# A change to a kernel

A Trainium2 kernel in Tile. Each change is traced through the code before it is run; then its result is given, and at the end why.

## The inputs

From the reference program:

~~~python
D_MODEL = 1024
BATCH = 1
SEQ = 512
DEPTH = 2
GRID_W = 64
HEAD_DIM = 64
Q_BLOCK = 128
ROPE_THETA = 10000.0
EPS = 1e-6
A_HEADS = 8
A_KV_HEADS = 2
B_HEADS = 8
B_Q_RANK = 384
B_KV_RANK = 256
B_NOPE = 64
B_ROPE = 32
B_V = 64
C_HEADS = 16
C_WIN_ROWS = 8
C_WIN_COLS = 16
D_FF = 4 * D_MODEL
A_Q = A_HEADS * HEAD_DIM
A_KV = A_KV_HEADS * HEAD_DIM
EVEN_SPLITS = (A_Q, A_Q + A_KV, A_Q + 2 * A_KV, A_Q + 2 * A_KV + B_Q_RANK,
               A_Q + 2 * A_KV + B_Q_RANK + B_KV_RANK)
EVEN_IN = A_Q + 2 * A_KV + B_Q_RANK + B_KV_RANK + B_ROPE
MIX_WIDTH = A_HEADS * HEAD_DIM + B_HEADS * B_V
C_WIDTH = C_HEADS * HEAD_DIM
N_EVEN = (DEPTH + 1) // 2
N_ODD = DEPTH // 2
kernel_name = "hybrid_gqa_mla_natten_encoder"
_drawn_inputs = setup_inputs
def setup_inputs(seed: int = 0) -> dict:
    key = jax.random.key(seed)
    ks = jax.random.split(key, 20)
    def w(k, shape, fan_in):
        return jax.random.normal(k, shape, jnp.float32) * (fan_in ** -0.5)
    def gain(k, shape):
        return 1.0 + 0.05 * jax.random.normal(k, shape, jnp.float32)
    return {
        "x": jax.random.normal(ks[0], (BATCH, SEQ, D_MODEL), jnp.float32),
        "norm_mix": gain(ks[1], (DEPTH, D_MODEL)),
        "ev_w_in": w(ks[2], (N_EVEN, D_MODEL, EVEN_IN), D_MODEL),
        "ev_a_q_norm": gain(ks[3], (N_EVEN, HEAD_DIM)),
        "ev_a_k_norm": gain(ks[4], (N_EVEN, HEAD_DIM)),
        "ev_b_q_norm": gain(ks[5], (N_EVEN, B_Q_RANK)),
        "ev_b_w_uq": w(ks[6], (N_EVEN, B_Q_RANK, B_HEADS * (B_NOPE + B_ROPE)), B_Q_RANK),
        "ev_b_kv_norm": gain(ks[7], (N_EVEN, B_KV_RANK)),
        "ev_b_w_ukv": w(ks[8], (N_EVEN, B_KV_RANK, B_HEADS * (B_NOPE + B_V)), B_KV_RANK),
        "ev_w_out": w(ks[9], (N_EVEN, MIX_WIDTH, D_MODEL), MIX_WIDTH),
        "od_w_qkv": w(ks[10], (N_ODD, D_MODEL, 3 * C_WIDTH), D_MODEL),
        "od_rpb": 0.1 * jax.random.normal(ks[11], (N_ODD, C_HEADS, 2 * C_WIN_ROWS - 1, 2 * C_WIN_COLS - 1), jnp.float32),
        "od_w_out": w(ks[12], (N_ODD, C_WIDTH, D_MODEL), C_WIDTH),
        "norm_ffn": gain(ks[13], (DEPTH, D_MODEL)),
        "ffn_w_up": w(ks[14], (DEPTH, D_MODEL, D_FF), D_MODEL),
        "ffn_w_down": w(ks[15], (DEPTH, D_FF, D_MODEL), D_FF),
        "final_norm": gain(ks[16], (D_MODEL,)),
    }
def setup_inputs(seed=0):
    import zlib
    import numpy as np
    out = dict(_drawn_inputs(seed))
    spreads = {}
    factors = {'norm_mix': 3.628,
     'ev_a_q_norm': 8.0,
     'ev_a_k_norm': 8.0,
     'ev_b_q_norm': 8.0,
     'ev_b_kv_norm': 8.0,
     'od_rpb': 7.032}
    for name, (base, spread) in spreads.items():
        noise = np.random.default_rng([zlib.crc32(name.encode()), seed]).standard_normal(out[name].shape)
        drawn = base * np.exp(spread * noise) if base else spread * noise
        out[name] = __import__('jax').numpy.asarray(drawn.astype(out[name].dtype))
    for name, factor in factors.items():
        out[name] = (out[name] * factor).astype(out[name].dtype)
    return out
~~~

## The kernel

This version passes the check below. Parts that the changes do not touch are left out, as marked.

~~~python
import math
from contextlib import ExitStack
import concourse.bass as bass
import concourse.tile as tile
from concourse import mybir
from concourse._compat import with_exitstack
F32 = mybir.dt.float32
F32R = mybir.dt.float32r
I32 = mybir.dt.int32
AF = mybir.ActivationFunctionType
ALU = mybir.AluOpType
AX = mybir.AxisListType
PSUM = bass.MemoryType.PSUM
S = 512
D = 1024
P = 128
KD = D // P
# ... lines 18 to 28 left out
def encoder_kernel(ctx: ExitStack, tc: tile.TileContext, ins, out, dbg=None):
# ... lines 30 to 35 left out
    pp = ctx.enter_context(tc.tile_pool(name="pp", bufs=5))
# ... lines 37 to 68 left out
    def scratch(dt=F32):
        return scp.tile([P, 512], dt, tag="sc", name=nm("sc"))
# ... lines 71 to 89 left out
    hT = keep([P, KD, S], F32, "hT")
# ... lines 91 to 283 left out
    class Seven:
# ... lines 285 to 293 left out
        def sums(self, kp, raw, eng=POOL, held=lambda z: z):
            t = scratch() if eng is DVE else Slot(F32)
# ... lines 296 to 417 left out
            for js in (range(4), range(4, 8)):
                for k in (0, 1):
                    for j in js:
                        one(k, j)
                        yield MM3
            U[0].free()
            U[1].free()
            for k in range(2, nk - 2):
                for j in range(8):
                    one(k, j)
                    yield MM3
                U[k].free()
            for j in range(8):
                for k in (nk - 2, nk - 1):
                    one(k, j)
                    yield MM3
                if j < 5:
                    evac(j, banks[j])
            for j in range(5, 8):
                tc.keep_in_program_order(evac(j, banks[j]))
            U[nk - 2].free()
            U[nk - 1].free()
        return run()
    def three(n):
        return [mmb() for _ in range(n)]
    def tiles(c0, n):
        return [(c0 + o, min(P, n - o)) for o in range(0, n, P)]
    def dense(w, xk, col0, ncols, evac, k0=0):
        for _ in product(w, k0, xk, tiles(col0, ncols), evac):
            pass
    class Fill:
        def __init__(self):
            self.q, self.credit = [], 0.0
        def add(self, name, gen):
            self.q.append((name, gen))
        def step(self):
            try:
                self.credit -= next(self.q[0][1])
            except StopIteration:
                self.q.pop(0)
        def run(self, us):
            self.credit += us
            while self.q and self.credit > 0:
                self.step()
            if not self.q:
                self.credit = 0.0
        def until(self, name):
            while any(n == name for n, _ in self.q):
                self.step()
            self.credit = min(self.credit, 0.0)
    fill = Fill()
    def mm3(o, wh, wl, xh, xl, first, last):
        PE.matmul(o, wh, xh, start=first, stop=False)
        PE.matmul(o, wh, xl, start=False, stop=False)
        PE.matmul(o, wl, xh, start=False, stop=last)
    def split_g(src, g, dst):
        ACT.activation(dst[:, 0, :], src, AF.Copy, scale=g)
        soon(lambda: DVE.scalar_tensor_tensor(dst[:, 1, :], src, g, f32(dst[:, 0, :]), op0=ALU.mult,
                                              op1=ALU.subtract))
    def sumsq_acc(k, acc, eng=None):
        sq = acc if k == 0 else scratch()
        ACT.activation(sq, hT[:, k, :], AF.Square)
        if k:
            (eng or POOL).tensor_tensor(acc, acc, sq, op=ALU.add)
    def compact_r(acc, b=None):
        b = b or stb()
        for i in range(4):
            PE.matmul(b[:, i : i + 1], acc[:, i * P : (i + 1) * P], ones[:, 0:1], start=True, stop=True)
        return rsqrt(b[:, 0:4], 4, 1.0 / D)
    def bcast_cols(col_ap, nparts, bk):
        for i in range(4):
            PE.transpose(bk[0:nparts, i * P : (i + 1) * P], col_ap(i), ident)
    X = [Slot() for _ in range(KD)]
    acc = pp.tile([P, S], F32, tag="p", name=nm("acc"))
    def make_x(k):
        b = stb()
        for j in range(4):
            o = 256 * j + P * (k % 2)
            PE.transpose(b[:, j * P : (j + 1) * P], xq[k // 2].t[:, o : o + P], ident)
        order = lambda z: z.rearrange("p (c r) -> p c r", r=ROWS)
# ... lines 498 to 504 stand in the diff
        DVE.scalar_tensor_tensor(x3[:, 1], bt, g, f32(x3[:, 0]), op0=ALU.mult, op1=ALU.subtract)
        if k == KD - 1:
            tc.keep_in_program_order(DVE.tensor_tensor(acc, acc, sq, op=ALU.add))
# ... lines 508 to 515 stand in the diff
        sq = scratch()
        ACT.activation(sq, hT[:, 1, :], AF.Square)
        POOL.tensor_tensor(acc, acc, sq, op=ALU.add)
    XP = [s_.pair() for s_ in X]
    sw16 = [q ^ 16 for q in range(32)]
    sw8 = [q ^ 8 for q in range(32)]
    def rope(src, cos, sin, mask, n=P, far=False):
        sh = scratch()
        if far:
            q = mask[0]
            for b in range(0, n, q):
                SP.dma_start(sh[b : b + q, :], src[b ^ q : (b ^ q) + q, :])
        else:
            DVE.stream_shuffle(sh[0:n, :], src[0:n, :], mask)
        c = scratch()
        POOL.tensor_tensor(c[0:n, :], src[0:n, :], cos[0:n, :], op=ALU.mult)
        (POOL if far else DVE).tensor_tensor(sh[0:n, :], sh[0:n, :], sin[0:n, :], op=ALU.mult)
        if far:
            return c, sh
        DVE.tensor_tensor(c[0:n, :], c[0:n, :], sh[0:n, :], op=ALU.add)
        return c
    def stats_to_tok(bk, n, name):
        st = scratch()
        ACT.activation(st[0:n, :], bk[0:n, :], AF.Copy)
        tb = stb()
        for i in range(4):
            PE.transpose(tb[:, i * n : (i + 1) * n], st[0:n, i * P : (i + 1) * P], ident[0:n, 0:n])
        return tok_roots(tb, n, name)
    def tok_roots(tb, n, name):
        v = keep([P, 4 * n], F32, name)
        v3 = v.rearrange("p (i n) -> p i n", i=4)
        DVE.tensor_tensor(v3, tb[:, 0 : 4 * n].rearrange("p (i n) -> p i n", i=4),
                          r0sq.unsqueeze(2).to_broadcast([P, 4, n]), op=ALU.mult)
        y = rsqrt(v, 4 * n)
        DVE.tensor_tensor(v3, y.rearrange("p (i n) -> p i n", i=4),
                          r0.unsqueeze(2).to_broadcast([P, 4, n]), op=ALU.mult)
        return v3
    QA = []
    ind = keep([P, 50], F32R, "ind")
    DVE.tensor_copy(ind, cst[:, C_I1 : C_I1 + 50])
    def squares(src):
        sq, t = scratch(), Slot()
        ACT.activation(sq, src, AF.Square)
        ACT.activation(t.pair()[:, 0, :], src, AF.Square)
        low = lambda eng: eng.tensor_tensor(t.pair()[:, 1, :], sq, f32(t.pair()[:, 0, :]), op=ALU.subtract)
        return t, low
    def stat(t, idx, total, lhs, bk, n):
        for z in range(2):
            PE.matmul(bk[0:n, :], lhs, t.pair()[:, z, :], start=idx == 0 and z == 0, stop=idx == total - 1 and z == 1)
        t.free()
    def ind1(t):
        return ind[:, 10 * t : 10 * t + 10]
    def ind2(t):
        return cst[:, C_I2 + 2 * t : C_I2 + 2 * t + 2]
    QS = [Slot(F32) for _ in range(2)]
    def ev_q(t, b):
        hold[f"sq{t}"], low = squares(b)
        if t:
            low(POOL)
        else:
            hold["low"] = low
        ACT.activation(QS[t // 2].t[:, S * (t % 2) : S * (t % 2) + S], b, AF.Copy, scale=gT[:, 45:46])
    def rope_q(t):
        QA.append(Slot())
        hold["rope"] = rope(QS[t // 2].t[:, S * (t % 2) : S * (t % 2) + S], cosA, sinA, sw16, far=True)
    def first_q():
        QA.append(Slot())
        src = QS[0].t[:, 0:S]
        sh, c = scratch(), scratch()
        POOL.tensor_tensor(c, src, cosA, op=ALU.mult)
        yield
        DVE.stream_shuffle(sh, src, sw16)
        DVE.tensor_tensor(sh, sh, sinA, op=ALU.mult)
        DVE.tensor_tensor(c, c, sh, op=ALU.add)
        q = QA[0].pair()
        for e in range(2):
            ACT.activation(q[64 * e : 64 * e + 64, e, :], c[64 * e : 64 * e + 64, :], AF.Copy)
        yield
        for e in range(2):
            a, z = 64 * e, 64 * (1 - e)
            DVE.tensor_tensor(q[z : z + 64, e, :], c[a : a + 64, :], f32(q[a : a + 64, e, :]), op=ALU.subtract)
        yield
    def sum_q(t):
# ... lines 599 to 602 left out
        lo = scratch(F32R)
# ... lines 604 to 628 left out
    def keys(krot, rs):
        rx = scratch()
# ... lines 631 to 635 left out
        kn = scratch()
# ... lines 637 to 672 left out
    def stat2(z, t, last, b):
        if t == 0:
            sqs[z] = Slot(F32)
        sq = sqs[z].t
        if t == 0:
            ACT.activation(sq[:, 0:512], b, AF.Square)
        else:
            ACT.activation(sq[:, 512:1024], b, AF.Square)
            POOL.tensor_tensor(sq[:, 0:512], sq[:, 0:512], sq[:, 512:1024], op=ALU.add)
# ... lines 682 to 723 left out
    def ev_kr(b):
        kc, kl = scratch(), scratch()
# ... lines 726 to 785 left out
    def projB(g, last):
# ... lines 787 to 790 left out
        def q_part():
            CQ = [s_.pair() for s_ in cqS]
            banks = three(3)
            for m in (2, 0, 1):
# ... lines 795 to 798 left out
                if m == 2:
                    qc = scratch()
# ... lines 801 to 816 left out
        def k_part():
            CK = [s_.pair() for s_ in ckS]
            banks = three(2)
            for m in range(2):
# ... lines 821 to 824 left out
                kn = scratch()
# ... lines 826 to 867 left out
    def out_proj(w, k0, ok, cols, name):
        def ev(j, b):
            m = cols[j]
            DVE.tensor_tensor(hT[:, m, :], hT[:, m, :], b, op=ALU.add)
# ... lines 872 to 877 left out
    def fold(o, e):
        if e == 0:
            hold["pair"] = scratch()
        a, c, pair = 64 * e, scratch(), hold["pair"]
# ... lines 882 to 939 left out
        for x in late_t:
            transpose(*x)
            while late_v:
                values(*late_v.pop(0))
            fill.run(1.5)
    def heads_A():
        for h in range(8):
            t, e, kv = h // 2, h % 2, h // 4
            if e == 0 and t < 3:
                rope_q(t + 1)
            q, k = QA[t].pair(), KA[kv].pair()
            def done(i, t=t, e=e):
                if e == 1 and t < 3 and i == 0:
                    sum_q(t + 1)
                if i == 3 and e:
                    QA[t].free()
                    if t % 2:
                        KA[t // 2].free()
            yield dict(e=e, done=done, scale=lambda i, h=h: scA[h][:, i : i + 1],
                       passes=lambda i, q=q, k=k, e=e: [(q[:, e, i * P : (i + 1) * P], k[:, z, :]) for z in range(2)],
                       vlhs=lambda kt, kv=kv: VAv[:, kt, kv, :], after=VA.free if h == 7 else lambda: None)
    def heads_B(g):
        fill.until(f"v{g}")
        Q, K, V = (QKV[g][z] for z in "QKV")
        vv = [s_.t.rearrange("p (i h e) -> p i h e", i=2, h=4) for s_ in V]
        for j in range(4):
            q, k = Q[j].pair(), K[j].pair()
            def passes(i, q=q, k=k):
                ts = slice(i * P, (i + 1) * P)
                return [(q[0:96, 0, ts], k[0:96, 0, :]), (q[0:96, 1, ts], k[0:96, 0, :]),
                        (q[0:96, 0, ts], k[0:96, 1, :])]
            def done(i, j=j):
                if i == 3:
                    Q[j].free()
                    K[j].free()
            def after(j=j):
                if j == 3:
                    for s_ in V:
                        s_.free()
            yield dict(e=j % 2, done=done, after=after, scale=lambda i: hold["scB"][:, i : i + 1], passes=passes,
                       vlhs=lambda kt, j=j: vv[kt // 2][:, kt % 2, j, :])
    rate = {"A": 1.5, 0: 1.5, 1: 0.75}
    def all_heads():
        yield from heads_A()
        projB(1, True)
        yield from heads_B(0)
        yield from heads_B(1)
    count = [0]
    def step(h, i):
        n = count[0]
        count[0] += 1
        if n == 0:
            hold["stq"] = stb()
        if n < 3:
            stat(hold[f"sq{n + 1}"], n, 3, ind1(n + 1)[:, 2:8], hold["stq"], 6)
        if n == 3:
            scales(hold["stq"], 6, "rsQ", 2, 6)
        if n == 6:
            rotary_load()
        if n == 10:
            rotary_parts()
        if n == 35:
            ok = [s_.pair() for s_ in O]
            assert len(ok) == 4
            fill.add(*out_proj(w_out, 0, ok, [0, 1, 2], "out"))
            fill.add(*out_proj(w_out, 0, ok, [3, 4, 5], "out"))
            fill.add(*out_proj(w_out, 0, ok, [6, 7], "out"))
        fill.run(1.5)
    others = product(w_in, 0, XP, tiles(128, 384), lambda j, b: ev_q(j + 1, b), lambda n: [sbk(), sbk(), ob()])
    first_z = product(w_in, 0, XP, tiles(768, 384), ev_cq, three)
    fill.add("z", first_z)
    fill.add("z", product(w_in, 0, XP, tiles(1152, 256), ev_ckv, three, eng=POOL))
    fill.add("z", rotary_key())
    fill.add("z", spread())
    projB(0, False)
    def opening():
        for k in range(6):
            if k == 0:
                first_w(0, 0)
                make_x(1)
# ... lines 1020 to 1025 stand in the diff
                use_w(k, 0)
                make_x(k + 2)
                use_w(k, 1)
                use_w(k, 2)
            if k + 4 < KD:
                load_w(k + 4)
            if k + 3 < KD:
                split_w(k + 3)
            if k == 3:
                SP.dma_start(rpA.t, ins["cst"][:, C_ROPE : C_ROPE + 2 * S])
                preload(1)
            if k == 4:
                preload(2)
        weights(0, 0)
        SP.dma_start(rpB.t, ins["cst"][:, C_ROPE + 2 * S : C_ROPE + 4 * S])
        gp = stb()
        PE.transpose(gp[:, 0:31], gs.t[32:63, 0:P], ident[32:63, 32:63])
        DVE.tensor_copy(gT[:, 16:47], gp[:, 0:31])
        def last_rows(m):
            for k in (6, 7):
                use_w(k, m)
        last_rows(0)
        sqk, low_k = squares(banks[0])
        kg, sh, krot = scratch(), scratch(), Slot(F32)
        ACT.activation(kg, banks[0], AF.Copy, scale=gT[:, 46:47])
        DVE.tensor_copy(r0, compact_r(acc, sbk()))
        DVE.tensor_tensor(r0sq, r0, r0, op=ALU.mult)
        last_rows(2)
        ev_q(0, banks[2])
        low_k(DVE)
        hold["low"](DVE)
        last_rows(1)
        q0 = first_q()
        next(q0)
        va = ev_va(banks[1])
        for n, _ in enumerate(others):
            if n == 0:
                next(va)
                DVE.stream_shuffle(sh, kg, sw16)
                DVE.tensor_tensor(kg, kg, cosA, op=ALU.mult)
                DVE.tensor_tensor(sh, sh, sinA, op=ALU.mult)
                DVE.tensor_tensor(krot.t[:, 0:S], kg, sh, op=ALU.add)
            elif n == 2:
                st = stb()
                stat(sqk, 0, 2, ind1(1)[:, 0:4], st, 4)
            elif n == 3:
                stat(hold["sq0"], 1, 2, ind1(0)[:, 0:4], st, 4)
            elif n == 5:
                rs = scales(st, 4, "rsA", 0, 2)
                ka = keys(krot, rs[:, :, 2:4])
                next(ka)
            elif n == 7:
                next(va)
            elif n == 13:
                next(ka)
                next(q0)
                next(ka)
            elif n == 14:
                next(va)
                next(q0)
        for _ in range(3):
            next(first_z)
    with fixed_order():
        opening()
    for s_ in xq:
        s_.free()
    gs.free()
    attend(all_heads(), step)
    fill.until("out")
    ok = [s_.pair() for s_ in O[4:]]
    flip[0] = 1
    for c in range(2):
        out_proj(w_out, 4, ok, [4 * c + j for j in range(4)], None)
    for s_ in O:
        s_.free()
    O.clear()
    SIZES = (6, 8, 16, 2), (6, 8, 14, 4)
    def first_product(l):
        w = ins["ffn_w_up"][l]
        X = [Slot() for _ in range(KD)]
        acc = pp.tile([P, S], F32, tag="p", name=nm("acc"))
        for k in range(KD):
            split_g(hT[:, k, :], gffn(l, k), X[k].pair())
            sumsq_acc(k, acc, DVE if l or k > 4 else POOL)
# ... lines 1110 to 1114 left out
        def ev(j, b):
            U.append(Slot())
            t = scratch()
            DVE.scalar_tensor_tensor(t, b, 0.0, rb, op0=ALU.max, op1=ALU.mult)
            uu = scratch()
            ACT.activation(uu, t, AF.Square)
            split(uu, U[-1].pair())
        def norm():
            r = compact_r(acc)
# ... lines 1124 to 1128 left out
        def x_sums(kp):
            raw = Slot(F32)
            for z in range(2):
                k = 2 * kp + z
                DVE.scalar_tensor_tensor(raw.t[:, S * z : S * z + S], hT[:, k, :], gffn(l, k), rb, op0=ALU.mult,
# ... lines 1134 to 1137 left out
        def finish(w_, to):
            held(ACT.activation(w_.t, w_.t, AF.Relu))
            held(ACT.activation(w_.t, w_.t, AF.Square))
# ... lines 1141 to 1249 left out
    def mlp(l, last=None, then=lambda: None):
# ... lines 1251 to 1268 left out
        def ev(m, b):
            return DVE.tensor_tensor(hT[:, m, :], hT[:, m, :], b, op=ALU.add)
# ... lines 1271 to 1305 left out
        for m in range(4):
            if m == 1 and not last:
                hold["tables"].free()
            def evac(w_):
                h2 = hT[:, 2 * m : 2 * m + 2, :]
# ... lines 1311 to 1321 left out
    def rows_r1():
        r1 = keep([P, 4], F32, "r1")
        DVE.tensor_copy(r1, compact_r(acc))
# ... lines 1325 to 1333 left out
    def projC(t):
        def ev(j, b):
            d = PC[t]
            n_ = scratch()
# ... lines 1338 to 1361 left out
            else:
# ... lines 1363 to 1367 left out
                lo = scratch(F32R)
# ... lines 1369 to 1432 left out
    acc = pp.tile([P, S], F32, tag="p", name=nm("acc"))
    for k in range(KD):
        split_g(hT[:, k, :], gmix(1, k), X[k].pair())
# ... lines 1436 to 1545 left out
    for n in range(23):
        next(first)
        if n == 2:
            for k in range(KD):
                sumsq_acc(k, acc, DVE)
# ... lines 1551 to 1589 left out
    def last_mlp():
# ... lines 1591 to 1598 left out
        def squares(j, c, b, o=0, n=S):
            sq = scratch()
            i = 4 * c + j + (o > 0)
            return ACT.activation(sq[:, 0:n], b[:, o : o + n], AF.Square, accum_out=ss[:, i : i + 1])
# ... lines 1603 to 1654 left out
        def seed(b, j, c, o=0, n=S):
            for q in range(o // P, (o + n) // P):
                PE.matmul(b[:, q * P : (q + 1) * P], hT[:, 4 * c + q, j * P : (j + 1) * P], ident, is_transpose=True,
# ... lines 1658 to 1754 left out
~~~

## The check

Each version is built for the chip and then run in the instruction-level simulator with its race detector on. The run must end, and the outputs must be finite and agree with the reference within bounds. A version can fail by a data race, a semaphore race, a deadlock, NaN or inf, wrong values, a read of memory that it has not written, or a refusal by the build. The simulator fills memory that was never written with NaN and refuses most reads of bytes that still belong to an earlier tile. Tile gives a tile its slot at its first write; tiles of one tag take their slots in the order in which the code first writes them, while other ready work may be reordered; a deadlock over slots is found when the kernel is built. The race detector takes semaphore waits and drains, with what follows from them, as order. Queue order serves between TensorE's matmuls and transposes, except in the row-tile case below; on another engine it does not order a compute instruction's write after an earlier compute instruction's read, whatever the distance. It also counts as data races, when nothing orders them, two engines on one PSUM bank and 32-partition quadrant, reads included; two matmuls from different row tiles of one tiling mode into one bank and quadrant; and two Pool instructions in which different Q7 cores both read or both write the same 16 partitions, the cores being counted from each operand's start partition. A wait on an engine's compute instruction covers its earlier compute instructions. Most reads of SBUF or PSUM bytes last written under another tensor's name are refused, padding included.

## Change 1, to the kernel above

~~~diff
--- before.py
+++ after.py
@@ -498,7 +498,7 @@
         bt = b.rearrange("p (r c) -> p c r", r=ROWS)
         x3 = X[k].t.rearrange("p (a c r) -> p a c r", a=2, r=ROWS)
         g = gmix(0, k)
-        sq = acc if k == 0 else scratch() if k > 1 else None
+        sq = scratch() if k > 1 else None
         ACT.activation(x3[:, 0], bt, AF.Copy, scale=g)
         if k > 1:
             ACT.activation(order(sq), bt, AF.Square)
@@ -508,8 +508,6 @@
             tc.keep_in_program_order(DVE.tensor_copy(order(hT[:, k, :]), bt))
             return
         DVE.tensor_copy(order(hT[:, k, :]), bt)
-        if k == 0:
-            ACT.activation(sq, hT[:, k, :], AF.Square)
         if k > 1:
             POOL.tensor_tensor(acc, acc, sq, op=ALU.add)
     def square_1():
@@ -1020,6 +1018,7 @@
                 first_w(0, 1)
                 first_w(1, 0)
                 split_w(2)
+                ACT.activation(acc, hT[:, 0, :], AF.Square)
                 make_x(2)
                 square_1()
             else:
~~~

### Trace

1. The diff, hunk by hunk.
 - Hunk 1: in `make_x`, `sq` becomes `scratch() if k > 1 else None`; the case `sq = acc` for k == 0 is gone. No shape or pool changes.
 - Hunk 2: `ACT.activation(sq, hT[:, k, :], AF.Square)` for k == 0 is removed. It was the first write of `acc` (tag "p", [128, 512] fp32, 2 KiB per partition).
 - Hunk 3: `ACT.activation(acc, hT[:, 0, :], AF.Square)` is added in `opening()`, at k == 0, between `split_w(2)` and `make_x(2)`.

2. Is `sq` used anywhere in `make_x` while it is None? For k = 0 and k = 1, the square `ACT.activation(order(sq), bt, AF.Square)` sits under `if k > 1`. The add for k == KD - 1 = 7 uses scratch. The last `POOL.tensor_tensor(acc, acc, sq, ...)` is under `if k > 1`. The only unguarded k == 0 use was the removed line. None is never passed to an instruction.

3. Which tile does `acc` name in the new line? `opening` assigns no local `acc`, so it reads the variable of `encoder_kernel`. That variable is rebound by a later `acc = pp.tile(...)` before the second layer's `split_g` loop, but `opening()` has already run by then. `first_product` has its own local `acc`. The new line, `make_x`, `square_1` and `compact_r(acc, sbk())` therefore all see the same tile.

4. Is `acc` read before its new first write? Sequence at k == 0: `first_w(0, 0)`, `make_x(1)`, `first_w(0, 1)`, `first_w(1, 0)`, `split_w(2)`, new square, `make_x(2)`, `square_1()`. `make_x(1)` has k = 1, so it copies into `hT[:, 1, :]` and adds nothing. The first `POOL.tensor_tensor(acc, acc, sq)` is in `make_x(2)`, one call after the new write. `square_1` adds row block 1 after that. Trips k = 1..5 call `make_x(3)` to `make_x(7)`, each adding once, the last on DVE. The bodies of `first_w` and `split_w` are left out; their printed calls take only indices.

5. Is `hT[:, 0, :]` written before the new read? Its writer is `DVE.tensor_copy(order(hT[:, k, :]), bt)` in `make_x(0)`. The printed calls are `make_x(1)`, `make_x(2)` and `make_x(k + 2)` for 3..7, so the call with 0 stands in a line left out. The products in `opening` use X[0], which only `make_x(0)` fills, so it has to precede the first `first_w` product or be part of it. Both places lie ahead of the new line. Nothing printed rewrites block 0 before `out_proj`, whose adds come after `opening()`. Same bytes, same name, same values.

6. Cross-engine order: DVE writes hT block 0, ACT reads it and writes `acc`, POOL reads and writes `acc`, DVE makes the k = 7 add, PE reads `acc` in `compact_r`. Each is an ordinary tile access, for which the framework derives the RAW and WAW waits. The new line is in no critical section. POOL's successive adds on `acc` and scratch all start at partition 0 and each Q7 core keeps its own 16 partitions, so no two cores meet on one range.

7. Operand legality: source `hT[:, 0, :]` and destination `acc` are both [128, 512] fp32 in SBUF, and ScalarE reads and writes SBUF. The instruction is the identical one, moved. Its ACT neighbours are whatever `split_w(2)` emits and `make_x(2)`'s scaled Copy into x3; neither printed access touches `acc`.

8. Slots: could the later first write of `acc` upset tag "p", with 5 buffers? Its slot is now taken at the new line instead of at `make_x(0)`. If an omitted line writes another "p" tile in between, the two swap their turn in the tag. That moves a slot claim later, and adds no live tile. No printed line in this stretch makes another "p" tile. The `scratch()` count is unchanged: k == 0 never took one, before or after.

9. Could `with fixed_order()` make a cycle? The new instruction needs only the block 0 copy, issued earlier, and its consumers come later in the same order. Every dependence points forward, so fixed order holds no loop here.

10. Numerically, the sum starts from block 0, then takes 2, 1, 3..7, the same sequence as before, so `r0` does not change.

11. Weighing: nothing found on printed lines. The riskiest access is the POOL read of `acc` in `make_x(2)`; it is closed by the new square standing directly ahead of that call. Residual risk is the unseen place of `make_x(0)` and unseen "p" tiles. The forecast is a pass.

Verdict before the run: it passes the check (chance of passing: 94 in 100).

### Result

The version passed the check.

## Why change 1 passed

A near version read memory that it had not written, or went out of bounds:

~~~text
RuntimeError: Attempt to read data for sbuf tensor acc_15_119 (id: 25) accessed memory that's uninitialized
~~~

From that version to this one:

~~~diff
--- before.py
+++ after.py
@@ -512,5 +512,4 @@
             POOL.tensor_tensor(acc, acc, sq, op=ALU.add)
     def square_1():
-        ACT.activation(acc, hT[:, 0, :], AF.Square)
         sq = scratch()
         ACT.activation(sq, hT[:, 1, :], AF.Square)
@@ -1020,4 +1019,5 @@
                 first_w(1, 0)
                 split_w(2)
+                ACT.activation(acc, hT[:, 0, :], AF.Square)
                 make_x(2)
                 square_1()
~~~

The removed line in `make_x` was the only printed write of this `acc` tile that did not also read it (`sumsq_acc` writes later tiles of that name). Every other printed write of this tile before `compact_r(acc, sbk())` is an add of the form `tensor_tensor(acc, acc, sq, op=ALU.add)`. The first of them in `opening()` comes from `make_x(2)`, through `if k > 1:`.

The new line `ACT.activation(acc, hT[:, 0, :], AF.Square)` stands directly before `make_x(2)`, so that POOL add finds written bytes.

The near version kept the same square inside `square_1()`, which is called after `make_x(2)`. There the code reads `acc` first and writes it second. The message names exactly this tensor: "sbuf tensor acc_15_119 ... accessed memory that's uninitialized". It does not name the reading instruction; the POOL add in `make_x(2)` is the likely one. Waits derived from tile accesses keep the order in which the code writes them and cannot move an initialising write ahead of a read written earlier. Had the read passed, the later square would also have overwritten block 2's share of the sum (not run).

The deciding rule, no read of memory never written, comes from the check's description and the message.

On a chip. No chip run of this version is shown, and a pass in the simulator leaves that open.

The trace in hindsight. The forecast was right. Step 4 decided it: it lists the calls at k == 0 and finds the first POOL add in `make_x(2)`, one call after the new write. The near version's message confirms that this boundary is the sensitive one. Step 5 rested on the unprinted call `make_x(0)`, and step 8 on unprinted "p" tiles; the pass settles both doubts for this version, as it does the fixed-order doubt of step 9. The recount of the sum's order also holds: block 0, then 2, 1, 3 to 7.

To carry over. When the write that starts an accumulator is moved out of the helper that made it, list the calls in program order and check that it still precedes the first `acc = acc + ...`, including adds hidden inside other helpers.
